# Row softmax over the first lengths[b] columns of each batch

A Trainium2 kernel in Tile, and a series of changes to it. Each change is traced through the code, then its result is given.

The kernel views each batch as 128 partitions by 16 rows of 256 columns and keeps up to twelve batches in the slots of `xt`. SP issues the batches' loads and stores, choosing for most loads the narrowest listed width that covers the batch's length; Pool zeroes the columns from 160 on in slots 1 to 11 before their first load. DVE takes the minimum of the data and `cap`, which is large and positive below the length and large and negative from the length on, ScalarE applies `EXP` in place with row sums, and DVE multiplies by the reciprocal sums. Hand-placed semaphores order the stages: `s_ld` from load to mask, `s_min` to ScalarE, `s_exp` back to DVE, `s_out` to the store, and `s_st` or `s_fill` to the next load of a slot.

## The reference

~~~python
import numpy as np
def setup_inputs():
    batch, heads, seq_q, seq_k = 16, 8, 256, 256
    return {
        "x": np.random.randn(batch, heads, seq_q, seq_k).astype(np.float32),
        "lengths": np.random.randint(seq_k // 2, seq_k, size=batch).astype(np.int32),
    }
def reference(x: np.ndarray, lengths: np.ndarray) -> np.ndarray:
    batch, heads, seq_q, seq_k = x.shape
    result = np.zeros_like(x)
    for b in range(batch):
        length = lengths[b]
        masked = x[b, :, :, :length].copy()
        masked = masked - np.max(masked, axis=-1, keepdims=True)
        exp_masked = np.exp(masked)
        result[b, :, :, :length] = exp_masked / np.sum(exp_masked, axis=-1, keepdims=True)
    return result.astype(np.float32)
import numpy as _np_drawn
_drawn = setup_inputs
def setup_inputs():
    _np_drawn.random.seed(256373062)
    return _drawn()
~~~

## The kernel

This version passes the check below.

~~~python
from contextlib import ExitStack
import concourse.bass as bass
import concourse.tile as tile
from concourse import bass_utils, mybir
from concourse._compat import with_exitstack
F32 = mybir.dt.float32
BF16 = mybir.dt.bfloat16
I32 = mybir.dt.int32
ALU = mybir.AluOpType
EXP = mybir.ActivationFunctionType.Exp
SP = mybir.EngineType.SP
DVE = mybir.EngineType.DVE
ACT = mybir.EngineType.Activation
@with_exitstack
def kernel_body(
    ctx: ExitStack,
    tc: tile.TileContext,
    x: bass.AP,
    lengths: bass.AP,
    out: bass.AP,
):
    nc = tc.nc
    P = nc.NUM_PARTITIONS
    batch, heads, seq_q, seq_k = x.shape
    rows = heads * seq_q
    assert rows % P == 0
    nt = rows // P
    half = nt // 2
    x_f = x.rearrange("b h q k -> b (h q) k").rearrange("b (p t) k -> b p t k", p=P)
    out_f = out.rearrange("b h q k -> b (h q) k").rearrange("b (p t) k -> b p t k", p=P)
    slots = min(12, batch)
    ahead = min(6, batch)
    widths = [160, 168, 176, 184, 192, 200, 208]
    low = widths[0]
    mid = seq_k // 2
    pool = ctx.enter_context(tc.tile_pool(name="all", bufs=1))
    psum = ctx.enter_context(tc.tile_pool(name="psum", bufs=1, space=bass.MemoryType.PSUM))
    xt = pool.tile([P, slots, nt, seq_k], F32, name="xt")
    word64 = pool.tile([1, batch], mybir.dt.int64, name="word64")
    word = word64.bitcast(I32)
    len_b = pool.tile([1, batch], BF16, name="len_b")
    ones = pool.tile([1, P], BF16, name="ones")
    len_f = psum.tile([P, batch], F32, name="len_f")
    len_s = pool.tile([P, batch], F32, name="len_s")
    iota_i = pool.tile([P, seq_k], I32, name="iota_i")
    iota_h = pool.tile([P, seq_k], F32, name="iota_h")
    cap = pool.tile([P, 4, seq_k], F32, name="cap")
    row_sum = pool.tile([P, batch, nt], F32, name="row_sum")
    inv_sum = pool.tile([P, batch, nt], F32, name="inv_sum")
    warm = pool.tile([P, 1], F32, name="warm")
    with tc.tile_critical(no_gpsimd_drain=True):
        sem = lambda n: ctx.enter_context(nc.semaphore(n))
        s_word = sem("s_word")
        s_ones = sem("s_ones")
        s_lenb = sem("s_lenb")
        s_lenf = sem("s_lenf")
        s_ld = [sem(f"s_ld{b}") for b in range(batch)]
        early = batch - slots
        s_st = [sem(f"s_st{b}") for b in range(early)] + [sem("s_st")] * slots
        s_iota = sem("s_iota")
        s_fill = sem("s_fill")
        s_v = sem("s_v")
        s_min = sem("s_min")
        s_exp = sem("s_exp")
        s_out = sem("s_out")
        def length(engine, b):
            return nc.values_load(
                word[0:1, 2 * b : 2 * b + 1],
                engines=[engine],
                skip_runtime_bounds_check_because="compared with constants, never an address",
            )
        def narrow(b, w):
            nc.sync.dma_start(
                out=xt[:, b % slots, :, :w], in_=x_f[b, :, :, :w]
            ).then_inc(s_ld[b], 16)
        def pick(v, b, ws):
            if len(ws) == 1:
                narrow(b, ws[0])
                return
            m = (len(ws) - 1) // 2
            with nc.sync.If(v <= ws[m]):
                pick(v, b, ws[: m + 1])
            with nc.sync.Else():
                pick(v, b, ws[m + 1 :])
        narrow(0, seq_k)
        nc.scalar.dma_start(out=word64, in_=lengths[None, :]).then_inc(s_word, 16)
        nc.sync.wait_ge(s_word, 16)
        for b in range(1, ahead):
            nc.sync.wait_ge(s_fill, b)
            pick(length(SP, b), b, [low, seq_k])
        for b in range(batch):
            nc.sync.wait_ge(s_out, b + 1)
            nc.sync.dma_start(out=out_f[b], in_=xt[:, b % slots]).then_inc(s_st[b], 16)
            n = b + ahead
            if n < batch:
                if n < slots:
                    nc.sync.wait_ge(s_fill, n)
                else:
                    nc.sync.wait_ge(s_st[n - slots], 16)
                pick(length(SP, n), n, widths + [seq_k])
        nc.sync.wait_ge(s_st[-1], 16 * slots)
        nc.gpsimd.memset(ones, 1.0).then_inc(s_ones, 1)
        nc.gpsimd.iota(
            iota_i, pattern=[[1, seq_k]], base=0, channel_multiplier=0
        ).then_inc(s_iota, 1)
        for b in range(1, slots):
            nc.gpsimd.memset(xt[:, b, :, low:], 0.0).then_inc(s_fill, 1)
        nc.tensor.wait_ge(s_ones, 1)
        nc.tensor.wait_ge(s_lenb, 1)
        nc.tensor.matmul(len_f, lhsT=ones, rhs=len_b, start=True, stop=True).then_inc(s_lenf, 1)
        v = 0
        def step(ins):
            nonlocal v
            v += 1
            ins.then_inc(s_v, 1)
        nc.vector.wait_ge(s_iota, 1)
        step(nc.vector.tensor_scalar(out=iota_h, in0=iota_i, scalar1=0.5, scalar2=None, op0=ALU.add))
        nc.vector.wait_ge(s_word, 16)
        nc.vector.tensor_copy(out=len_b, in_=word[:, ::2]).then_inc(s_lenb, 1)
        nc.vector.wait_ge(s_lenf, 1)
        step(nc.vector.tensor_copy(out=len_s, in_=len_f))
        nc.vector.wait_ge(s_v, v)
        def make_cap(b):
            step(
                nc.vector.tensor_scalar(
                    out=cap[:, b % 4, :],
                    in0=iota_h,
                    scalar1=len_s[:, b : b + 1],
                    scalar2=-1.0e30,
                    op0=ALU.subtract,
                    op1=ALU.mult,
                )
            )
            return v
        cap_at = {b: make_cap(b) for b in range(2)}
        def clip(b, lo, hi):
            t = xt[:, b % slots]
            return nc.vector.tensor_tensor(
                out=t[:, :, lo:hi],
                in0=t[:, :, lo:hi],
                in1=cap[:, b % 4, None, lo:hi].to_broadcast([P, nt, hi - lo]),
                op=ALU.min,
            )
        def mask(b):
            if b + 1 < batch and b + 1 not in cap_at:
                cap_at[b + 1] = make_cap(b + 1)
            v_len = length(DVE, b)
            nc.vector.wait_ge(s_v, cap_at[b])
            nc.vector.wait_ge(s_ld[b], 16)
            with nc.vector.If(v_len < mid):
                clip(b, 0, mid)
            clip(b, mid, seq_k).then_inc(s_min, 1)
        mask(0)
        for b in range(batch):
            if b + 1 < batch:
                mask(b + 1)
            t = xt[:, b % slots]
            for h in range(2):
                s = slice(h * half, (h + 1) * half)
                nc.vector.wait_ge(s_exp, 2 * b + h + 1)
                step(nc.vector.reciprocal(out=inv_sum[:, b, s], in_=row_sum[:, b, s]))
                nc.vector.wait_ge(s_v, v)
                ins = nc.vector.tensor_tensor(
                    out=t[:, s, :],
                    in0=t[:, s, :],
                    in1=inv_sum[:, b, s, None].to_broadcast([P, half, seq_k]),
                    op=ALU.mult,
                )
            ins.then_inc(s_out, 1)
        nc.scalar.activation(out=warm, in_=nc.const_aps.tensor(0.0, (P, 1), F32), func=EXP)
        for first, last in ((0, slots), (slots, batch)):
            with nc.Fori(first, last, 1, engines=[ACT]) as i:
                nc.scalar.wait_ge(s_min, i + 1)
                slot = i - first
                for j in range(nt):
                    e = xt[:, bass.ds(slot, 1), j, :]
                    ins = nc.scalar.activation(
                        out=e,
                        in_=e,
                        func=EXP,
                        accum_out=row_sum[:, bass.ds(i, 1), j],
                    )
                    if (j + 1) % half == 0:
                        ins.then_inc(s_exp, 1)
_INS = ['x', 'lengths']
_OUTS = [((16, 8, 256, 256), 'float32')]
def kernel(**inputs):
    import numpy as _np
    import concourse.bacc as _bacc
    import concourse.tile as _tile
    from concourse import mybir as _mybir
    from concourse.bass_utils import run_bass_kernel_spmd as _run
    nc = _bacc.Bacc("TRN2", target_bir_lowering=False, num_devices=1)
    arrays, args = {}, []
    for name in _INS:
        a = _np.ascontiguousarray(inputs[name])
        if a.dtype.kind in "iu":
            a = a.astype(_np.int64)
        arrays[f"in_{name}_dram"] = a
        args.append(nc.dram_tensor(f"in_{name}_dram", a.shape, _mybir.dt.from_np(a.dtype), kind="ExternalInput").ap())
    for i, (shape, dtype) in enumerate(_OUTS):
        dt = _mybir.dt.from_np(_np.dtype(dtype))
        args.append(nc.dram_tensor(f"out_{i}_dram", shape, dt, kind="ExternalOutput").ap())
    with _tile.TileContext(nc) as tc:
        kernel_body(tc, *args)
    r = _run(nc, [arrays], core_ids=[0])
    got = tuple(r.results[0][f"out_{i}_dram"] for i in range(len(_OUTS)))
    return got[0]
~~~

## The check

Each version is built for the chip and then run in the instruction-level simulator with its race detector on. The run must end, and the outputs must be finite and agree with the reference within bounds. A version can fail by a data race (a PSUM bank conflict among them), a semaphore race, a deadlock, NaN or inf, wrong values, a read of memory that it has not written, or a refusal by the build. The simulator fills memory that was never written with NaN and refuses most reads of bytes that still belong to an earlier tile. Tile gives a tile its slot at its first write; tiles of one tag take their slots in the order in which the code first writes them, while other ready work may be reordered; a deadlock over slots is found when the kernel is built.

## Change 1, to the kernel above

~~~diff
--- before.py
+++ after.py
@@ -29,9 +29,10 @@
     x_f = x.rearrange("b h q k -> b (h q) k").rearrange("b (p t) k -> b p t k", p=P)
     out_f = out.rearrange("b h q k -> b (h q) k").rearrange("b (p t) k -> b p t k", p=P)
     slots = min(12, batch)
-    ahead = min(6, batch)
-    widths = [160, 168, 176, 184, 192, 200, 208]
+    ahead = min(4, batch)
+    widths = list(range(160, 248, 8))
     low = widths[0]
+    parts = [slice(0, half), slice(half, half + half // 2), slice(half + half // 2, nt)]
     mid = seq_k // 2
     pool = ctx.enter_context(tc.tile_pool(name="all", bufs=1))
     psum = ctx.enter_context(tc.tile_pool(name="psum", bufs=1, space=bass.MemoryType.PSUM))
~~~

The change lowers `ahead` from 6 to 4, extends `widths` from seven steps ending at 208 to eleven ending at 240, and defines a list `parts` that nothing reads. Two things are to be checked: whether each `s_fill` and `s_st[n - slots]` wait still precedes the load of its slot and can be met, and whether `xt` columns beyond every selectable width hold finite written data.

Pool raises `s_fill` once per memset in `for b in range(1, slots)`, eleven times in all, and the memset of slot b gives count b. SP waits for 1, 2 and 3 in the first loop, and in the main loop for n = 4 to 11, where n = b + 4. For n = 12 to 15 it waits on `s_st[0]` to `s_st[3]`, each raised by one store; those stores go out at b = 0 to 3 and the waits stand at b = 8 to 11. DVE's pass b needs load b + 1, which SP issues after `s_out` reaches b - 2, and DVE has raised it b times by then. Every wait precedes its load and can be met.

`v <= ws[m]` selects a width no smaller than the length, from 160 to 240 in steps of 8, or 256. A load fills columns 0 to w - 1 and the memset columns 160 to 255, so slots 1 to 11 are whole. Slot 0 is first loaded at `seq_k`, and slots 0 to 3 are reused holding 256 normalised columns. Leftover columns lie beyond the length, where `cap` is at most -5e29 and the exponential is 0.

Verdict: it passes the check.

Result: the version passed the check.

## Change 2, to the kernel above

~~~diff
--- before.py
+++ after.py
@@ -11,6 +11,7 @@
 SP = mybir.EngineType.SP
 DVE = mybir.EngineType.DVE
 ACT = mybir.EngineType.Activation
+POOL = mybir.EngineType.Pool
 @with_exitstack
 def kernel_body(
     ctx: ExitStack,
@@ -69,42 +70,50 @@
                 engines=[engine],
                 skip_runtime_bounds_check_because="compared with constants, never an address",
             )
-        def narrow(b, w):
-            nc.sync.dma_start(
+        def narrow(engine, b, w):
+            engine.dma_start(
                 out=xt[:, b % slots, :, :w], in_=x_f[b, :, :, :w]
             ).then_inc(s_ld[b], 16)
         def pick(v, b, ws):
             if len(ws) == 1:
-                narrow(b, ws[0])
+                if ws[0] < seq_k:
+                    narrow(nc.gpsimd, b, ws[0])
                 return
             m = (len(ws) - 1) // 2
-            with nc.sync.If(v <= ws[m]):
+            with nc.gpsimd.If(v <= ws[m]):
                 pick(v, b, ws[: m + 1])
-            with nc.sync.Else():
+            with nc.gpsimd.Else():
                 pick(v, b, ws[m + 1 :])
-        narrow(0, seq_k)
+        narrow(nc.sync, 0, seq_k)
         nc.scalar.dma_start(out=word64, in_=lengths[None, :]).then_inc(s_word, 16)
+        for b in range(1, ahead):
+            narrow(nc.sync, b, seq_k)
         nc.sync.wait_ge(s_word, 16)
-        for b in range(1, ahead):
-            nc.sync.wait_ge(s_fill, b)
-            pick(length(SP, b), b, [low, seq_k])
         for b in range(batch):
             nc.sync.wait_ge(s_out, b + 1)
             nc.sync.dma_start(out=out_f[b], in_=xt[:, b % slots]).then_inc(s_st[b], 16)
             n = b + ahead
             if n < batch:
-                if n < slots:
-                    nc.sync.wait_ge(s_fill, n)
-                else:
+                if n >= slots:
                     nc.sync.wait_ge(s_st[n - slots], 16)
-                pick(length(SP, n), n, widths + [seq_k])
+                v = length(SP, n)
+                with nc.sync.If(v > widths[-1]):
+                    narrow(nc.sync, n, seq_k)
         nc.sync.wait_ge(s_st[-1], 16 * slots)
         nc.gpsimd.memset(ones, 1.0).then_inc(s_ones, 1)
         nc.gpsimd.iota(
             iota_i, pattern=[[1, seq_k]], base=0, channel_multiplier=0
         ).then_inc(s_iota, 1)
-        for b in range(1, slots):
+        for b in range(ahead, slots):
             nc.gpsimd.memset(xt[:, b, :, low:], 0.0).then_inc(s_fill, 1)
+        nc.gpsimd.wait_ge(s_word, 16)
+        for n in range(ahead, batch):
+            if n < slots:
+                nc.gpsimd.wait_ge(s_fill, n - ahead + 1)
+            else:
+                nc.gpsimd.wait_ge(s_st[n - slots], 16)
+            v = length(POOL, n)
+            pick(v, n, widths + [seq_k])
         nc.tensor.wait_ge(s_ones, 1)
         nc.tensor.wait_ge(s_lenb, 1)
         nc.tensor.matmul(len_f, lhsT=ones, rhs=len_b, start=True, stop=True).then_inc(s_lenf, 1)
~~~

The change loads the first `ahead` batches at full width, then splits later loads between `nc.sync` for lengths above `widths[-1]` and `nc.gpsimd` for the rest. Two things are to be checked: whether every full-width sync load is ordered after the `xt` memset of its slot, and whether exactly one queue issues the load that raises `s_ld[n]` for every length.

Pool's queue holds the memset of `ones`, the iota, then six memsets for slots 6 to 11, each raising `s_fill`. Pool's own loads wait for `n - ahead + 1` while `n < slots`, but on SP the only `s_fill` or `s_st` wait kept before a load stands under `if n >= slots:`. Take n = 7, reached at b = 1. SP has waited for `s_word` and for `s_out` of 2; DVE, behind those increments, has waited for `s_iota`, for `s_lenf` (behind `s_ones`) and for `s_ld[0]` to `s_ld[2]`, which are SP loads.

The furthest Pool instruction in that chain is the iota. The memset of slot 7 stands two instructions later and writes columns 160 to 255; with `lengths[7]` above 208, SP's load writes columns 0 to 255 of the same slot. No line orders the two writes, and a memset landing second would zero loaded data. Each slot from 6 to 10 has this gap when its batch is longer than 208.

For the second place, SP loads when `v > widths[-1]`, and Pool's 256 leaf, reached under the same condition, issues nothing. One queue raises `s_ld[n]`, yet the two writes to slot 7 race.

Verdict: it fails with a data race.

Result: the version failed with a data race.

~~~text
RaceCondition: Single-core race (core 0)
WRITE(xt_61) without proper synchronization with prior op WRITE(xt_61) which is Pool instruction #9, but this WRITE is only synchronized with Pool instructions through #7. The current op is SDMA packets on HWDGE queue of SP (qSPDynamicHW) engines 0,1,2,3,4,5,6,7,8,9,10,11,12,13,14,15 (#8 on engine 0).
Prior Instruction I-203 :  PL Memset out=[dt.float32@xt_61_set+28832:[[49152, 128], [256, 16], [1, 96]]] mode=Const constant=0  update:S[s_fill]++1
Current Instruction I-100 :  SP DMACopy out=[dt.float32@xt_61_set+28672:[[49152, 128], [1, 4096]]] in=[dt.float32@in_x_dram_set+3670016:[[4096, 128], [1, 4096]]] queue=qSPDynamicHW mode=Copy oob_is_err=True cce_op=AluOpType.bypass single_packet=False ant_dge_precooked=True  update:S[s_ld7]+=16
~~~

## Change 3, to the kernel above

This one passes the check and is taken as given; a later change starts from it.

~~~diff
--- before.py
+++ after.py
@@ -11,6 +11,7 @@
 SP = mybir.EngineType.SP
 DVE = mybir.EngineType.DVE
 ACT = mybir.EngineType.Activation
+POOL = mybir.EngineType.Pool
 @with_exitstack
 def kernel_body(
     ctx: ExitStack,
~~~

## Change 4, on top of change 3

~~~diff
--- before.py
+++ after.py
@@ -70,42 +70,52 @@
                 engines=[engine],
                 skip_runtime_bounds_check_because="compared with constants, never an address",
             )
-        def narrow(b, w):
-            nc.sync.dma_start(
+        def narrow(engine, b, w):
+            engine.dma_start(
                 out=xt[:, b % slots, :, :w], in_=x_f[b, :, :, :w]
             ).then_inc(s_ld[b], 16)
         def pick(v, b, ws):
             if len(ws) == 1:
-                narrow(b, ws[0])
+                if ws[0] < seq_k:
+                    narrow(nc.gpsimd, b, ws[0])
                 return
             m = (len(ws) - 1) // 2
-            with nc.sync.If(v <= ws[m]):
+            with nc.gpsimd.If(v <= ws[m]):
                 pick(v, b, ws[: m + 1])
-            with nc.sync.Else():
+            with nc.gpsimd.Else():
                 pick(v, b, ws[m + 1 :])
-        narrow(0, seq_k)
+        narrow(nc.sync, 0, seq_k)
         nc.scalar.dma_start(out=word64, in_=lengths[None, :]).then_inc(s_word, 16)
+        for b in range(1, ahead):
+            narrow(nc.sync, b, seq_k)
         nc.sync.wait_ge(s_word, 16)
-        for b in range(1, ahead):
-            nc.sync.wait_ge(s_fill, b)
-            pick(length(SP, b), b, [low, seq_k])
         for b in range(batch):
             nc.sync.wait_ge(s_out, b + 1)
             nc.sync.dma_start(out=out_f[b], in_=xt[:, b % slots]).then_inc(s_st[b], 16)
             n = b + ahead
             if n < batch:
                 if n < slots:
-                    nc.sync.wait_ge(s_fill, n)
+                    nc.sync.wait_ge(s_fill, n - ahead + 1)
                 else:
                     nc.sync.wait_ge(s_st[n - slots], 16)
-                pick(length(SP, n), n, widths + [seq_k])
+                v = length(SP, n)
+                with nc.sync.If(v > widths[-1]):
+                    narrow(nc.sync, n, seq_k)
         nc.sync.wait_ge(s_st[-1], 16 * slots)
         nc.gpsimd.memset(ones, 1.0).then_inc(s_ones, 1)
         nc.gpsimd.iota(
             iota_i, pattern=[[1, seq_k]], base=0, channel_multiplier=0
         ).then_inc(s_iota, 1)
-        for b in range(1, slots):
+        for b in range(ahead, slots):
             nc.gpsimd.memset(xt[:, b, :, low:], 0.0).then_inc(s_fill, 1)
+        nc.gpsimd.wait_ge(s_word, 16)
+        for n in range(ahead, batch):
+            if n < slots:
+                nc.gpsimd.wait_ge(s_fill, n - ahead + 1)
+            else:
+                nc.gpsimd.wait_ge(s_st[n - slots], 16)
+            v = length(POOL, n)
+            pick(v, n, widths + [seq_k])
         nc.tensor.wait_ge(s_ones, 1)
         nc.tensor.wait_ge(s_lenb, 1)
         nc.tensor.matmul(len_f, lhsT=ones, rhs=len_b, start=True, stop=True).then_inc(s_lenf, 1)
~~~

The change loads the first `ahead` batches at full width, then lets `nc.sync` load lengths above `widths[-1]` and `nc.gpsimd` the rest, both waiting on `s_fill` or `s_st`. Two things are to be checked: whether `s_fill` reaching `n - ahead + 1` covers the memset of slot `n`, and whether exactly one queue raises `s_ld[n]` for every length.

Pool's memsets run over `range(ahead, slots)`, slots 6 to 11, and raise `s_fill` one by one, so slot n gives increment n - 5. Both queues wait for `n - ahead + 1`, which is n - 5: 1 for slot 6 and 6 for slot 11. The Trainium skill's GPSIMD Engine Reference states that an instruction completes when all eight cores have finished it, and that each core takes the next after its own share, so count n - 5 includes the memset of slot n. Slots 0 to 5 get no memset and a first load of 256 columns. For n = 12 to 15 both queues wait for 16 on `s_st[0]` to `s_st[3]`, the one store that reads the old slot.

Both queues compare the same `word`, after waiting for `s_word` of 16. Above 208, SP's `If` loads 256 columns, and Pool descends to the leaf 256, which `if ws[0] < seq_k:` leaves empty. At 208 or below, SP issues no load and Pool reaches exactly one leaf from 160 to 208. Each `s_ld[n]` therefore gets 16 once, and DVE's wait for it is met.

Verdict: it passes the check.

Result: the version passed the check.

## Change 5, on top of change 4

~~~diff
--- before.py
+++ after.py
@@ -30,15 +30,18 @@
     x_f = x.rearrange("b h q k -> b (h q) k").rearrange("b (p t) k -> b p t k", p=P)
     out_f = out.rearrange("b h q k -> b (h q) k").rearrange("b (p t) k -> b p t k", p=P)
     slots = min(12, batch)
-    ahead = min(6, batch)
-    widths = [160, 168, 176, 184, 192, 200, 208]
+    ahead = min(4, batch)
+    widths = list(range(160, 248, 8))
     low = widths[0]
+    parts = [slice(0, half), slice(half, half + half // 2), slice(half + half // 2, nt)]
     mid = seq_k // 2
     pool = ctx.enter_context(tc.tile_pool(name="all", bufs=1))
     psum = ctx.enter_context(tc.tile_pool(name="psum", bufs=1, space=bass.MemoryType.PSUM))
     xt = pool.tile([P, slots, nt, seq_k], F32, name="xt")
     word64 = pool.tile([1, batch], mybir.dt.int64, name="word64")
     word = word64.bitcast(I32)
+    word64_p = pool.tile([1, batch], mybir.dt.int64, name="word64_p")
+    word_p = word64_p.bitcast(I32)
     len_b = pool.tile([1, batch], BF16, name="len_b")
     ones = pool.tile([1, P], BF16, name="ones")
     len_f = psum.tile([P, batch], F32, name="len_f")
@@ -52,6 +55,7 @@
     with tc.tile_critical(no_gpsimd_drain=True):
         sem = lambda n: ctx.enter_context(nc.semaphore(n))
         s_word = sem("s_word")
+        s_word_p = sem("s_word_p")
         s_ones = sem("s_ones")
         s_lenb = sem("s_lenb")
         s_lenf = sem("s_lenf")
@@ -66,56 +70,51 @@
         s_out = sem("s_out")
         def length(engine, b):
             return nc.values_load(
-                word[0:1, 2 * b : 2 * b + 1],
+                (word_p if engine == POOL else word)[0:1, 2 * b : 2 * b + 1],
                 engines=[engine],
                 skip_runtime_bounds_check_because="compared with constants, never an address",
             )
-        def narrow(engine, b, w):
+        def load(engine, b, w):
             engine.dma_start(
                 out=xt[:, b % slots, :, :w], in_=x_f[b, :, :, :w]
             ).then_inc(s_ld[b], 16)
+        load(nc.sync, 0, seq_k)
+        nc.scalar.dma_start(out=word64, in_=lengths[None, :]).then_inc(s_word, 16)
+        for b in range(1, ahead):
+            load(nc.sync, b, seq_k)
+        for b in range(batch):
+            for k, s in enumerate(parts):
+                if k < 2:
+                    nc.sync.wait_ge(s_out, 2 * b + k + 1)
+                nc.sync.dma_start(
+                    out=out_f[b, :, s, :], in_=xt[:, b % slots, s, :]
+                ).then_inc(s_st[b], 16)
+        nc.sync.wait_ge(s_st[-1], 16 * len(parts) * slots)
         def pick(v, b, ws):
             if len(ws) == 1:
-                if ws[0] < seq_k:
-                    narrow(nc.gpsimd, b, ws[0])
+                load(nc.gpsimd, b, ws[0])
                 return
             m = (len(ws) - 1) // 2
             with nc.gpsimd.If(v <= ws[m]):
                 pick(v, b, ws[: m + 1])
             with nc.gpsimd.Else():
                 pick(v, b, ws[m + 1 :])
-        narrow(nc.sync, 0, seq_k)
-        nc.scalar.dma_start(out=word64, in_=lengths[None, :]).then_inc(s_word, 16)
-        for b in range(1, ahead):
-            narrow(nc.sync, b, seq_k)
-        nc.sync.wait_ge(s_word, 16)
-        for b in range(batch):
-            nc.sync.wait_ge(s_out, b + 1)
-            nc.sync.dma_start(out=out_f[b], in_=xt[:, b % slots]).then_inc(s_st[b], 16)
-            n = b + ahead
-            if n < batch:
-                if n < slots:
-                    nc.sync.wait_ge(s_fill, n - ahead + 1)
-                else:
-                    nc.sync.wait_ge(s_st[n - slots], 16)
-                v = length(SP, n)
-                with nc.sync.If(v > widths[-1]):
-                    narrow(nc.sync, n, seq_k)
-        nc.sync.wait_ge(s_st[-1], 16 * slots)
-        nc.gpsimd.memset(ones, 1.0).then_inc(s_ones, 1)
+        nc.gpsimd.dma_start(out=word64_p, in_=lengths[None, :]).then_inc(s_word_p, 16)
         nc.gpsimd.iota(
             iota_i, pattern=[[1, seq_k]], base=0, channel_multiplier=0
         ).then_inc(s_iota, 1)
+        nc.gpsimd.memset(ones, 1.0).then_inc(s_ones, 1)
+        nc.gpsimd.wait_ge(s_v, 1)
         for b in range(ahead, slots):
             nc.gpsimd.memset(xt[:, b, :, low:], 0.0).then_inc(s_fill, 1)
-        nc.gpsimd.wait_ge(s_word, 16)
+        nc.gpsimd.wait_ge(s_word_p, 16)
+        nc.gpsimd.wait_ge(s_ld[ahead - 2], 16)
         for n in range(ahead, batch):
             if n < slots:
                 nc.gpsimd.wait_ge(s_fill, n - ahead + 1)
             else:
-                nc.gpsimd.wait_ge(s_st[n - slots], 16)
-            v = length(POOL, n)
-            pick(v, n, widths + [seq_k])
+                nc.gpsimd.wait_ge(s_st[n - slots], 16 * len(parts))
+            pick(length(POOL, n), n, widths + [seq_k])
         nc.tensor.wait_ge(s_ones, 1)
         nc.tensor.wait_ge(s_lenb, 1)
         nc.tensor.matmul(len_f, lhsT=ones, rhs=len_b, start=True, stop=True).then_inc(s_lenf, 1)
@@ -177,7 +176,7 @@
                     in1=inv_sum[:, b, s, None].to_broadcast([P, half, seq_k]),
                     op=ALU.mult,
                 )
-            ins.then_inc(s_out, 1)
+                ins.then_inc(s_out, 1)
         nc.scalar.activation(out=warm, in_=nc.const_aps.tensor(0.0, (P, 1), F32), func=EXP)
         for first, last in ((0, slots), (slots, batch)):
             with nc.Fori(first, last, 1, engines=[ACT]) as i:
~~~

The change moves all later loads to `nc.gpsimd` with its own `word64_p`, splits each store into three `parts`, and raises `s_out` once per half. Two things are to be checked: whether each store's `s_out` wait covers the rows it reads, and whether the `s_st` thresholds of `16 * len(parts)` mean that every store from a slot has landed before its reload.

DVE now raises `s_out` inside the loop over h, so half h of batch b gives count 2b + h + 1, ending at 32. SP waits for 2b + 1 before storing rows 0 to 7 and for 2b + 2 before rows 8 to 11. The third part, rows 12 to 15, has no wait of its own, but SP has already passed 2b + 2 when it issues it, and half 1 covers rows 8 to 15. Every store reads finished rows, and the last `s_out` wait asks for 32.

Batches 0 to 3 each own a semaphore that three stores raise by 16, so 48 is reached only when all three have landed; the Trainium skill's page DMA: Bandwidth & Descriptors says only the full count shows that. Pool waits for 48 on `s_st[n - slots]` for n = 12 to 15. The final wait, 16 * 3 * 12 = 576, equals what batches 4 to 15 add to the shared semaphore.

Pool's new waits close no circle: `s_v` of 1 needs only the iota issued above it, `s_ld[2]` is an SP load behind no wait, and `s_word_p` follows Pool's own DMA. Slots 4 to 11 are filled from column 160 before their loads.

Verdict: it passes the check.

Result: the version passed the check.

## Change 6, on top of change 4

~~~diff
--- before.py
+++ after.py
@@ -30,15 +30,27 @@
     x_f = x.rearrange("b h q k -> b (h q) k").rearrange("b (p t) k -> b p t k", p=P)
     out_f = out.rearrange("b h q k -> b (h q) k").rearrange("b (p t) k -> b p t k", p=P)
     slots = min(12, batch)
-    ahead = min(6, batch)
-    widths = [160, 168, 176, 184, 192, 200, 208]
+    ahead = min(4, batch)
+    widths = list(range(160, 248, 8))
     low = widths[0]
+    quarter = nt // 4
+    cuts = lambda b: (
+        [0, half, half + quarter, nt]
+        if b < slots - 2
+        else [0, half, nt]
+        if b < slots or b == batch - 1
+        else [0, nt]
+    )
+    def parts(b):
+        return [slice(i, j) for i, j in zip(cuts(b), cuts(b)[1:])]
     mid = seq_k // 2
     pool = ctx.enter_context(tc.tile_pool(name="all", bufs=1))
     psum = ctx.enter_context(tc.tile_pool(name="psum", bufs=1, space=bass.MemoryType.PSUM))
     xt = pool.tile([P, slots, nt, seq_k], F32, name="xt")
     word64 = pool.tile([1, batch], mybir.dt.int64, name="word64")
     word = word64.bitcast(I32)
+    word64_p = pool.tile([1, batch], mybir.dt.int64, name="word64_p")
+    word_p = word64_p.bitcast(I32)
     len_b = pool.tile([1, batch], BF16, name="len_b")
     ones = pool.tile([1, P], BF16, name="ones")
     len_f = psum.tile([P, batch], F32, name="len_f")
@@ -49,9 +61,10 @@
     row_sum = pool.tile([P, batch, nt], F32, name="row_sum")
     inv_sum = pool.tile([P, batch, nt], F32, name="inv_sum")
     warm = pool.tile([P, 1], F32, name="warm")
+    sem = lambda n: ctx.enter_context(nc.semaphore(n))
     with tc.tile_critical(no_gpsimd_drain=True):
-        sem = lambda n: ctx.enter_context(nc.semaphore(n))
         s_word = sem("s_word")
+        s_word_p = sem("s_word_p")
         s_ones = sem("s_ones")
         s_lenb = sem("s_lenb")
         s_lenf = sem("s_lenf")
@@ -66,56 +79,50 @@
         s_out = sem("s_out")
         def length(engine, b):
             return nc.values_load(
-                word[0:1, 2 * b : 2 * b + 1],
+                (word_p if engine == POOL else word)[0:1, 2 * b : 2 * b + 1],
                 engines=[engine],
                 skip_runtime_bounds_check_because="compared with constants, never an address",
             )
-        def narrow(engine, b, w):
+        def load(engine, b, w):
             engine.dma_start(
                 out=xt[:, b % slots, :, :w], in_=x_f[b, :, :, :w]
             ).then_inc(s_ld[b], 16)
+        load(nc.sync, 0, seq_k)
+        nc.scalar.dma_start(out=word64, in_=lengths[None, :]).then_inc(s_word, 16)
+        for b in range(1, ahead):
+            load(nc.sync, b, seq_k)
+        for b in range(batch):
+            for s in parts(b):
+                nc.sync.wait_ge(s_out, 2 * b + (s.stop - 1) // half + 1)
+                nc.sync.dma_start(
+                    out=out_f[b, :, s, :], in_=xt[:, b % slots, s, :]
+                ).then_inc(s_st[b], 16)
+        nc.sync.wait_ge(s_st[-1], 16 * sum(len(parts(b)) for b in range(early, batch)))
         def pick(v, b, ws):
             if len(ws) == 1:
-                if ws[0] < seq_k:
-                    narrow(nc.gpsimd, b, ws[0])
+                load(nc.gpsimd, b, ws[0])
                 return
             m = (len(ws) - 1) // 2
             with nc.gpsimd.If(v <= ws[m]):
                 pick(v, b, ws[: m + 1])
             with nc.gpsimd.Else():
                 pick(v, b, ws[m + 1 :])
-        narrow(nc.sync, 0, seq_k)
-        nc.scalar.dma_start(out=word64, in_=lengths[None, :]).then_inc(s_word, 16)
-        for b in range(1, ahead):
-            narrow(nc.sync, b, seq_k)
-        nc.sync.wait_ge(s_word, 16)
-        for b in range(batch):
-            nc.sync.wait_ge(s_out, b + 1)
-            nc.sync.dma_start(out=out_f[b], in_=xt[:, b % slots]).then_inc(s_st[b], 16)
-            n = b + ahead
-            if n < batch:
-                if n < slots:
-                    nc.sync.wait_ge(s_fill, n - ahead + 1)
-                else:
-                    nc.sync.wait_ge(s_st[n - slots], 16)
-                v = length(SP, n)
-                with nc.sync.If(v > widths[-1]):
-                    narrow(nc.sync, n, seq_k)
-        nc.sync.wait_ge(s_st[-1], 16 * slots)
-        nc.gpsimd.memset(ones, 1.0).then_inc(s_ones, 1)
+        nc.gpsimd.dma_start(out=word64_p, in_=lengths[None, :]).then_inc(s_word_p, 16)
         nc.gpsimd.iota(
             iota_i, pattern=[[1, seq_k]], base=0, channel_multiplier=0
         ).then_inc(s_iota, 1)
+        nc.gpsimd.memset(ones, 1.0).then_inc(s_ones, 1)
+        nc.gpsimd.wait_ge(s_v, 1)
         for b in range(ahead, slots):
             nc.gpsimd.memset(xt[:, b, :, low:], 0.0).then_inc(s_fill, 1)
-        nc.gpsimd.wait_ge(s_word, 16)
+        nc.gpsimd.wait_ge(s_word_p, 16)
+        nc.gpsimd.wait_ge(s_ld[ahead - 2], 16)
         for n in range(ahead, batch):
             if n < slots:
                 nc.gpsimd.wait_ge(s_fill, n - ahead + 1)
             else:
-                nc.gpsimd.wait_ge(s_st[n - slots], 16)
-            v = length(POOL, n)
-            pick(v, n, widths + [seq_k])
+                nc.gpsimd.wait_ge(s_st[n - slots], 16 * len(parts(n - slots)))
+            pick(length(POOL, n), n, widths + [seq_k])
         nc.tensor.wait_ge(s_ones, 1)
         nc.tensor.wait_ge(s_lenb, 1)
         nc.tensor.matmul(len_f, lhsT=ones, rhs=len_b, start=True, stop=True).then_inc(s_lenf, 1)
@@ -177,7 +184,7 @@
                     in1=inv_sum[:, b, s, None].to_broadcast([P, half, seq_k]),
                     op=ALU.mult,
                 )
-            ins.then_inc(s_out, 1)
+                ins.then_inc(s_out, 1)
         nc.scalar.activation(out=warm, in_=nc.const_aps.tensor(0.0, (P, 1), F32), func=EXP)
         for first, last in ((0, slots), (slots, batch)):
             with nc.Fori(first, last, 1, engines=[ACT]) as i:
~~~

The change moves later loads to `nc.gpsimd` with its own `word64_p`, cuts stores into a per-batch number of pieces through `parts(b)`, and raises `s_out` per half. Two things are to be checked: whether the `s_out` threshold computed from `s.stop` covers each stored slice, and whether the `s_st` thresholds match the number of pieces stored on each semaphore.

With `half` of 8 and `quarter` of 4, `parts(b)` gives rows 0-7, 8-11 and 12-15 for b below 10, two halves for b = 10, 11 and 15, and all sixteen rows for b = 12 to 14. The threshold is `2 * b + (s.stop - 1) // half + 1`: stop 8 gives 2b + 1, stops 12 and 16 give 2b + 2. DVE raises `s_out` after each half, so 2b + 1 means rows 0 to 7 are normalised and 2b + 2 means all sixteen. Each slice waits for the half holding its last row, and the largest wait, 32, equals the increments of 16 batches.

Pool reloads slots 0 to 3 at n = 12 to 15 after `16 * len(parts(n - slots))`, which is 48, on semaphores that batches 0 to 3 own; three stores raise each by 16. The shared semaphore gets 6 * 3 + 2 * 2 + 3 * 1 + 2 = 27 stores from batches 4 to 15, and the final sum asks for 16 * 27 = 432.

Pool's waits before its load loop need only its iota through `s_v`, its own DMA of `word64_p`, and SP's unblocked load 2. Its memsets of slots 4 to 11 precede their loads through `s_fill`.

Verdict: it passes the check.

Result: the version passed the check.
